# A change to a kernel

A Trainium2 kernel in raw Bass. Each change is traced through the code before it is run; then its result is given, and at the end why.

## The inputs

From the reference program:

~~~python
D_MODEL = 1024
BATCH = 1
SEQ = 256
DEPTH = 2
CHUNK = 64
Q_BLOCK = 128
HEAD_DIM = 64
ROPE_THETA = 10000.0
EPS = 1e-6
A_HEADS = 4
A_VDIM = 2 * HEAD_DIM
B_HEADS = 8
C_CHANNELS = 512
CONV_WIDTH = 31
D_HEADS = 8
LEFT_CHUNKS = 8
BAND_CHUNKS = LEFT_CHUNKS + 1
BAND = BAND_CHUNKS * CHUNK
MAX_REL = 128
D_FF = 2816
N_EXPERTS = 8
TOP_K = 2
D_FF_EXPERT = 3584
N_PAIR = DEPTH // 2
A_QK = A_HEADS * 2 * HEAD_DIM
A_V = A_HEADS * A_VDIM
B_W = B_HEADS * HEAD_DIM
D_W = D_HEADS * HEAD_DIM
EVEN_SPLITS = (A_QK, A_QK, A_V, B_W, B_W, B_W)
ODD_SPLITS = (C_CHANNELS, C_CHANNELS, D_W, D_W, D_W)
EVEN_IN = sum(EVEN_SPLITS)
ODD_IN = sum(ODD_SPLITS)
EVEN_MIX = A_V + B_W
ODD_MIX = C_CHANNELS + D_W
kernel_name = 'hybrid_streaming_diff_stickbreak_conformer_moe'
_drawn_inputs = setup_inputs
def setup_inputs(seed: int = 0) -> dict:
    key = jax.random.key(seed)
    ks = iter(jax.random.split(key, 32))
    nrm = lambda shape, scale: jax.random.normal(next(ks), shape, jnp.float32) * scale
    gain = lambda shape: 1.0 + nrm(shape, 0.02)
    P = N_PAIR
    return {
        'x': nrm((BATCH, SEQ, D_MODEL), 1.0),
        'ev_norm_mix': gain((P, D_MODEL)),
        'ev_w_in': nrm((P, D_MODEL, EVEN_IN), D_MODEL ** -0.5),
        'ev_lambda_q1': nrm((P, HEAD_DIM), 0.1),
        'ev_lambda_k1': nrm((P, HEAD_DIM), 0.1),
        'ev_lambda_q2': nrm((P, HEAD_DIM), 0.1),
        'ev_lambda_k2': nrm((P, HEAD_DIM), 0.1),
        'ev_subln': gain((P, A_VDIM)),
        'ev_w_out': nrm((P, EVEN_MIX, D_MODEL), EVEN_MIX ** -0.5),
        'ev_norm_ffn': gain((P, D_MODEL)),
        'ev_ffn_gate': nrm((P, D_MODEL, D_FF), D_MODEL ** -0.5),
        'ev_ffn_up': nrm((P, D_MODEL, D_FF), D_MODEL ** -0.5),
        'ev_ffn_down': nrm((P, D_FF, D_MODEL), D_FF ** -0.5),
        'od_norm_mix': gain((P, D_MODEL)),
        'od_w_in': nrm((P, D_MODEL, ODD_IN), D_MODEL ** -0.5),
        'od_conv_w': nrm((P, CONV_WIDTH, C_CHANNELS), CONV_WIDTH ** -0.5),
        'od_conv_b': nrm((P, C_CHANNELS), 0.02),
        'od_conv_ln_g': gain((P, C_CHANNELS)),
        'od_conv_ln_b': nrm((P, C_CHANNELS), 0.02),
        'od_rel_bias': nrm((P, D_HEADS, 2 * MAX_REL + 1), 0.2),
        'od_w_out': nrm((P, ODD_MIX, D_MODEL), ODD_MIX ** -0.5),
        'od_norm_ffn': gain((P, D_MODEL)),
        'od_router': nrm((P, D_MODEL, N_EXPERTS), D_MODEL ** -0.5),
        'od_exp_gate': nrm((P, N_EXPERTS, D_MODEL, D_FF_EXPERT), D_MODEL ** -0.5),
        'od_exp_up': nrm((P, N_EXPERTS, D_MODEL, D_FF_EXPERT), D_MODEL ** -0.5),
        'od_exp_down': nrm((P, N_EXPERTS, D_FF_EXPERT, D_MODEL), D_FF_EXPERT ** -0.5),
        'final_norm': gain((D_MODEL,)),
    }
def setup_inputs(seed=0):
    import zlib
    import numpy as np
    out = dict(_drawn_inputs(seed))
    spreads = {}
    factors = {'ev_lambda_q2': 200.0,
     'od_conv_ln_g': 27.496,
     'od_conv_ln_b': 28.6,
     'final_norm': 21.896,
     'ev_subln': 3.483,
     'ev_norm_ffn': 2.814,
     'od_rel_bias': 16.579,
     'od_norm_mix': 6.865,
     'od_conv_b': 4.141,
     'od_norm_ffn': 8.0}
    for name, (base, spread) in spreads.items():
        noise = np.random.default_rng([zlib.crc32(name.encode()), seed]).standard_normal(out[name].shape)
        drawn = base * np.exp(spread * noise) if base else spread * noise
        out[name] = jnp.asarray(drawn.astype(out[name].dtype))
    for name, factor in factors.items():
        out[name] = (out[name] * factor).astype(out[name].dtype)
    return out
~~~

## The kernel

This version passes the check below. Parts that the changes do not touch are left out, as marked.

~~~python
from contextlib import ExitStack
import numpy as np
import concourse.bass as bass
from concourse import mybir
ALU = mybir.AluOpType
ACT = mybir.ActivationFunctionType
AX = mybir.AxisListType.X
F32 = mybir.dt.float32
F32R = mybir.dt.float32r
I32 = mybir.dt.int32
U32 = mybir.dt.uint32
P = 128
SEQ = 256
T = SEQ // P
D = 1024
KD = D // P
C = 512
# ... lines 18 to 21 left out
D_FF = 2816
E_FF = 3584
N_EXP = 8
# ... lines 25 to 32 left out
RAW = 6
RING = 3
HALF = 2048
FFC = D_FF // C
EC = E_FF // C
# ... lines 38 to 41 left out
G_OIN = G_DOWN + D_FF // 256
G_OOUT = G_OIN + 10
# ... lines 44 to 70 stand in the diff
    ang = ang.reshape(T, P, half).transpose(1, 0, 2).reshape(P, T * half)
    c[:, K_COS:K_COS + T * half] = np.cos(ang)
# ... lines 73 to 80 stand in the diff
        def sb(name, shape, dt=F32, at=ctx):
            return at.enter_context(nc.sbuf_tensor(name, shape, dt))
        def sem(name):
            return ctx.enter_context(nc.semaphore(name))
        raw = sb("raw", [P, RAW, HALF])
# ... lines 86 to 99 stand in the diff
            e_lo = sb("e_lo", [P, KD, SEQ], F32R, even)
            with ExitStack() as tmp:
# ... lines 102 to 135 left out
        with ExitStack() as odd:
# ... lines 137 to 158 left out
            o_r = sb("o_r", [P, T, HEADS], F32, odd)
            bn6 = sb("bn6", [P, T, 6], F32, odd)
# ... lines 161 to 208 stand in the diff
        hi_done = sem("hi_done")
        lo_done = sem("lo_done")
        pe_half = sem("pe_half")
        S = {n: sem(n) for n in (
# ... lines 213 to 215 left out
            "lam_sum lam_exp b_z b_ln b_sp b_cum b_w b_pv b_ev mx_tr mx_hi mx_lo op_add "
# ... lines 217 to 223 stand in the diff
        n_ss = [sem(f"n_ss{i}") for i in range(NORMS + 1)]
        n_std = [sem(f"n_std{i}") for i in range(NORMS + 1)]
        n_xn = [sem(f"n_xn{i}") for i in range(NORMS)]
        n_tr = [sem(f"n_tr{i}") for i in range(NORMS)]
# ... lines 228 to 261 left out
        EG = w["od_exp_gate"][0].rearrange("e (k p) n -> p e k n", p=P)
        EU = w["od_exp_up"][0].rearrange("e (k p) n -> p e k n", p=P)
        ED = w["od_exp_down"][0].rearrange("e (b p) n -> p e b n", p=P)
        def expert_src(e, u):
            one = bass.ds(e, 1)
            if u < 4 * EC:
                m, c0, k0 = (EG, EU)[u // 2 % 2], u // 4 * C, u % 2 * 4
                return m[:, one, k0:k0 + 4, c0:c0 + C].rearrange("p e k n -> p (e k) n"), 4
            b0 = 2 * (u - 4 * EC)
            return ED[:, one, b0:b0 + 2, :].rearrange("p e b n -> p (e b) n"), 2
        def gm(j, u):
            return j * JOB + (G_MOE + u)
        block = ctx.enter_context(nc.Block())
        @block.sync
        def _(sp_):
            def load_half(g, s, src, k):
                if not isinstance(g, int) or g >= RAW:
                    sp_.wait_ge(lo_done, g - (RAW - 1))
                    if not isinstance(g, int):
# ... lines 281 to 287 stand in the diff
            for g in range(RAW):
                load_half(g, g % RAW, *static_src(g))
            for i, name in enumerate(("ev_lambda_q1", "ev_lambda_k1", "ev_lambda_q2", "ev_lambda_k2")):
                sp_.dma_start(lam_in[:, i, :], w[name].broadcast_to([P, HD])).then_inc(S["lam_ld"], 16)
            sp_.dma_start(subln[:], w["ev_subln"].broadcast_to([P, P])).then_inc(S["sub_in"], 16)
            for g in range(RAW, G_OIN + RAW):
                load_half(g, g % RAW, *static_src(g))
            sp_.wait_ge(S["f_add"], 4)
            for r0, rn, name in ((0, TAPS, "od_conv_w"), (TAPS, 1, "od_conv_b"),
                                 (TAPS + 1, 1, "od_conv_ln_g"), (TAPS + 2, 1, "od_conv_ln_b")):
                src = w[name][0] if rn > 1 else w[name]
                sp_.dma_start(conv_row[r0:r0 + rn, :], src).then_inc(S["crow_in"], 16)
            sp_.dma_start(rel_in[:], w["od_rel_bias"][0]).then_inc(S["rel_ld"], 16)
            sp_.wait_ge(S["rel_rv"], 2)
            sp_.dma_start(rel_dram.ap(), rel_rev[:]).then_inc(S["rel_st"], 16)
            sp_.wait_ge(S["rel_st"], 16)
            hankel = bass.AP(rel_dram, 0, [[1, P], [3 * P, HEADS], [1, SEQ]])
            sp_.dma_start(bias[:], hankel).then_inc(S["bias_in"], 16)
            for g in range(G_OIN + RAW, G_MOE):
                load_half(g, g % RAW, *static_src(g))
            for u in range(RAW):
                load_half(G_MOE + u, (G_MOE + u) % RAW, *expert_src(0, u))
# ... lines 310 to 329 stand in the diff
            def link(ins):
                chain[0] += 1
                ins.then_inc(S["act_chain"], 1)
                act.wait_ge(S["act_chain"], chain[0])
            def hi(g, s, landed):
                act.wait_ge(raw_in[s], landed)
                if not isinstance(g, int) or g >= RING:
                    act.wait_ge(pe_half, g - (RING - 1))
                r = (s % RING)
                act.copy(whi[:, r, :], raw[:, s, :]).then_inc(hi_done, 1)
# ... lines 340 to 451 left out
            for t in range(T):
# ... lines 453 to 455 left out
                for s in range(HEADS):
                    src = ps[:, 0 if t == 0 else 2:, :].rearrange("p b c -> p (b c)")[:, s * n_k:(s + 1) * n_k]
# ... lines 458 to 470 left out
            act.copy(o_hi[:, 0:4, :], cv[:]).then_inc(S["c_hi"], 1)
# ... lines 472 to 475 left out
            for g in range(G_OOUT, G_MOE):
# ... lines 477 to 528 stand in the diff
            chain = [0]
            def link(ins):
                chain[0] += 1
                ins.then_inc(S["dve_chain"], 1)
                dve.wait_ge(S["dve_chain"], chain[0])
            def lo(g, s):
                dve.wait_ge(hi_done, g + 1)
                r = s % RING
                dve.tensor_tensor(wlo[:, r, :], raw[:, s, :], whi[:, r, :].bitcast(F32),
                                  ALU.subtract).then_inc(lo_done, 1)
            def lo_static(g):
                lo(g, g % RAW)
            def norm_rstd(n, junk):
                for t in range(T):
                    dve.tensor_tensor_reduce(out=junk[:, t, :], in0=x[:, t, :], in1=x[:, t, :], scale=1.0,
                                             scalar=0.0, op0=ALU.mult, op1=ALU.add,
                                             accum_out=ss[:, n, t:t + 1]).then_inc(n_ss[n], 1)
                dve.wait_ge(n_std[n], 1)
                link(dve.reciprocal(rstd[:, n, :], std[:, n, :]))
# ... lines 548 to 760 left out
            dve.tensor_tensor(o_lo[:, 0:4, :], cv[:], o_hi[:, 0:4, :].bitcast(F32), ALU.subtract).then_inc(S["c_lo"], 1)
            for t in range(T):
                dve.wait_ge(S["od_hi"], t + 1)
                tt = slice(t * P, (t + 1) * P)
                dve.tensor_tensor(o_lo[:, 4:8, tt], ps[:, 4 + t, :].rearrange("p (k s) -> p k s", k=4),
                                  o_hi[:, 4:8, tt].bitcast(F32), ALU.subtract).then_inc(S["od_lo"], 1)
            for g in range(G_OOUT, G_MOE):
                lo_static(g + RING)
                q = g - G_OOUT
                if q % 2:
                    n = q // 2
                    dve.wait_ge(pe_half, g + 1)
                    residual(n, (2 * n, 2 * n + 1), S["oo_add"])
# ... lines 774 to 786 stand in the diff
            link(dve.tensor_copy(logit[:], ps[:, 0:T, 0:N_EXP]))
# ... lines 788 to 790 left out
            for t in range(T):
                last = dve.max_index(topi[:, t, :], top[:, t, :], logit[:, t, :])
# ... lines 793 to 799 stand in the diff
            link(last)
            dve.tensor_tensor(sel[:], hot[:, :, 0, :], hot[:, :, 1, :], ALU.add).then_inc(S["sel_s"], 1)
            dve.wait_ge(S["g_exp"], 2)
# ... lines 803 to 809 stand in the diff
            for t in range(T):
                last = dve.scalar_tensor_tensor(out=comb[:, t, 0:N_EXP], in0=hot[:, t, 1, :], scalar=gate[:, t, 2:3],
# ... lines 812 to 814 left out
            dve.wait_ge(S["cnt_mm"], 1)
            for t in range(T):
                last = dve.scalar_tensor_tensor(out=slot[:, t, 0:N_EXP], in0=ps[:, 2 + t, 0:N_EXP], scalar=1.0,
# ... lines 818 to 892 stand in the diff
            def mm3(dst, a_hi, a_lo, b_hi, b_lo, start, stop):
                pe.matmul(dst, a_hi, b_hi, start=start, stop=False)
                pe.matmul(dst, a_hi, b_lo, start=False, stop=False)
                return pe.matmul(dst, a_lo, b_hi, start=False, stop=stop)
            def half_cols(g, r, a_hi, a_lo, k0, kn, banks, wd, start, stop, rows):
                pe.wait_ge(lo_done, g + 1)
                bh, bl = cols_view(whi[:, r, :], kn), cols_view(wlo[:, r, :], kn)
                for t, rs in enumerate(rows):
                    for k in range(kn):
                        last = mm3(ps[:, banks[t], 0:wd], a_hi[:, k0 + k, rs], a_lo[:, k0 + k, rs],
                                   bh[:, k, :], bl[:, k, :], start and k == 0, stop and k == kn - 1)
                last.then_inc(pe_half, 1)
            def half_rows(g, r, a_hi, a_lo, b0, banks, first, final, rows):
                pe.wait_ge(lo_done, g + 1)
                bh, bl = cols_view(whi[:, r, :], 2), cols_view(wlo[:, r, :], 2)
                for t, rs in enumerate(rows):
                    for k in range(2):
                        for h in range(2):
                            hs = slice(h * C, (h + 1) * C)
                            last = mm3(ps[:, banks[t][h], :], a_hi[:, b0 + k, rs], a_lo[:, b0 + k, rs],
                                       bh[:, k, hs], bl[:, k, hs], first and k == 0, final and k == 1)
                last.then_inc(pe_half, 1)
            BOTH = [slice(0, P), slice(P, SEQ)]
            def turn4(dst_bank, src_of, done, n=4):
                for i in range(n):
                    last = pe.transpose(ps[:, dst_bank, i * P:(i + 1) * P], src_of(i), ident)
                last.then_inc(done, 1)
            def norm_turn(n):
                for b in range(2 * T):
# ... lines 922 to 928 stand in the diff
            pe.wait_ge(n_lo[0], 2 * T)
# ... lines 930 to 938 left out
            for i in range(8):
# ... lines 940 to 942 left out
                c0 = (0, C, 3 * C, 4 * C)[part]
# ... lines 944 to 946 left out
            def scores(t, kT, extra, done):
                n_k = P * (t + 1)
                per = C // n_k
                for b in range(HEADS // per):
                    bank = (0 if t == 0 else 2) + b
# ... lines 952 to 1105 left out
            for b2 in range(2):
                for b in range(2):
                    for t in range(T):
                        blk = 2 * b2 + b
# ... lines 1110 to 1123 left out
            pe.wait_ge(S["r_lo_s"], 1)
# ... lines 1125 to 1129 left out
            last.then_inc(S["r_mm"], 1)
            pe.wait_ge(S["sel_s"], 1)
            lexc = cst[:, K_LEXC:K_LEXC + P]
            pe.matmul(ps[:, 2, 0:N_EXP], lexc, sel[:, 0, :], start=True, stop=True)
            pe.matmul(ps[:, 3, 0:N_EXP], ones, sel[:, 0, :], start=True, stop=False)
# ... lines 1135 to 1193 stand in the diff
        'od_w_out', 'od_norm_ffn', 'od_router', 'od_exp_gate', 'od_exp_up', 'od_exp_down', 'final_norm']
# ... lines 1195 to 1209 left out
~~~

## The check

Each version is built for the chip and then run in the instruction-level simulator with its race detector on. The run must end, and the outputs must be finite and agree with the reference within bounds. A version can fail by a data race, a semaphore race, a deadlock, NaN or inf, wrong values, a read of memory that it has not written, or a refusal by the build. The simulator fills memory that was never written with NaN and refuses most reads of bytes that still belong to an earlier tile.

## Change 1, to the kernel above

~~~diff
--- before.py
+++ after.py
@@ -44,27 +44,26 @@
 G_MOE = G_OOUT + 4
 JOB = 6 * EC
 assert JOB % RAW == 0 and JOB % RING == 0 and G_MOE % RING == 0
-OVERFLOW = 3
-JOBS = N_EXP + OVERFLOW
-K_IDENT, K_NTRI, K_DMASK, K_LEXC, K_ONES, K_IOTA, K_NONES = (P * i for i in range(7))
-K_IOTA8 = P * 7
-K_COS = K_IOTA8 + 8
+LEAD = 2
+K_IDENT, K_IOTA, K_IOTA8 = 0, P, 3 * P
+K_KEPT = K_IOTA8 + 8
+K_NTRI, K_DMASK, K_LEXC, K_ONES, K_NONES, K_FLIP, K_ROW = (P * i for i in range(7))
+K_COL = K_ROW + P
+K_COS = K_COL + SEQ
 K_SIN = K_COS + T * 32
-K_ROW = K_SIN + T * 32
-K_COL = K_ROW + P
-K_FLIP = K_COL + SEQ
-K_ALL = K_FLIP + P
+K_ALL = K_SIN + T * 32
 def constants():
-    c = np.zeros((P, K_ALL), np.float32)
+    kept, c = np.zeros((P, K_KEPT), np.float32), np.zeros((P, K_ALL), np.float32)
     p, i = np.arange(P)[:, None], np.arange(P)[None, :]
-    c[:, K_IDENT:K_IDENT + P] = p == i
+    kept[:, K_IDENT:K_IDENT + P] = p == i
+    kept[:, K_IOTA:K_IOTA + SEQ] = np.arange(SEQ)
+    kept[:, K_IOTA8:K_IOTA8 + 8] = np.arange(8)
     c[:, K_NTRI:K_NTRI + P] = np.where(p >= i, -1.0, 0.0)
     c[:, K_DMASK:K_DMASK + P] = np.where(p >= i, NEG, 0.0)
     c[:, K_LEXC:K_LEXC + P] = p < i
     c[:, K_ONES:K_ONES + P] = 1.0
-    c[:, K_IOTA:K_IOTA + P] = i
     c[:, K_NONES:K_NONES + P] = -1.0
-    c[:, K_IOTA8:K_IOTA8 + 8] = np.arange(8)
+    c[:, K_FLIP:K_FLIP + P] = p + i == P - 1
     half = HD // 2
     freq = (np.float32(10000.0) ** (-np.arange(half, dtype=np.float32) * np.float32(2.0) / np.float32(HD)))
     ang = np.arange(SEQ, dtype=np.float32)[:, None] * freq.astype(np.float32)[None, :]
@@ -73,8 +72,7 @@
     c[:, K_SIN:K_SIN + T * half] = np.sin(ang)
     c[:, K_ROW:K_ROW + P] = i < CHUNK
     c[:, K_COL:K_COL + SEQ] = np.where(np.arange(SEQ) >= SEQ - CHUNK, NEG, 0.0)
-    c[:, K_FLIP:K_FLIP + P] = p + i == P - 1
-    return c
+    return np.concatenate([kept, c], axis=1)
 def trunk(nc, w, out):
     ctx = ExitStack()
     with ctx:
@@ -86,14 +84,16 @@
         whi = sb("whi", [P, RING, HALF], F32R)
         wlo = sb("wlo", [P, RING, HALF], F32R)
         x = sb("x", [P, T, D])
-        cst = sb("cst", [P, K_ALL])
+        kept = sb("kept", [P, K_KEPT])
         gains_row = sb("gains_row", [4 * KD, P])
         gains = sb("gains", [P, 4, KD])
         ss = sb("ss", [P, 5, T])
         std = sb("std", [P, 5, T])
         rstd = sb("rstd", [P, 5, T])
         eps = sb("eps", [P, 1])
-        ident = cst[:, K_IDENT:K_IDENT + P]
+        ident = kept[:, K_IDENT:K_IDENT + P]
+        layers = ExitStack()
+        cst = sb("cst", [P, K_ALL], F32, layers)
         ones = cst[:, K_ONES:K_ONES + P]
         with ExitStack() as even:
             e_hi = sb("e_hi", [P, KD, SEQ], F32R, even)
@@ -161,48 +161,43 @@
             bn2 = sb("bn2", [P, T, 2], F32, odd)
             bsd = sb("bsd", [P, T], F32, odd)
             brs = sb("brs", [P, T], F32, odd)
+        layers.close()
         with ExitStack() as moe:
             with ExitStack() as tmp:
+                sb("cst_still", [P, K_ALL], F32, tmp)
                 m_hi = sb("m_hi", [P, KD, SEQ], F32R, tmp)
                 m_lo = sb("m_lo", [P, KD, SEQ], F32R, tmp)
+                m_full = sb("m_full", [P, 2 * T, C], F32, tmp)
+                m_xn = sb("m_xn", [P, T, D], F32, tmp)
+                gain_row = sb("gain_row", [P, D], F32, tmp)
+                router = sb("router", [P, KD, N_EXP], F32, tmp)
+                r_hi = sb("r_hi", [P, KD, N_EXP], F32R, tmp)
+                r_lo = sb("r_lo", [P, KD, N_EXP], F32R, tmp)
+                logit = sb("logit", [P, T, N_EXP], F32, tmp)
+                top = sb("top", [P, T, 8], F32, tmp)
+                topi = sb("topi", [P, T, 8], U32, tmp)
+                topf = sb("topf", [P, T, 8], F32, tmp)
+                gate = sb("gate", [P, T, 4], F32, tmp)
+                hot = sb("hot", [P, T, 2, N_EXP], F32, tmp)
+                sel = sb("sel", [P, T, N_EXP], F32, tmp)
             with ExitStack() as tmp:
-                ea_hi = sb("ea_hi", [P, E_FF // P, P], F32R, tmp)
-                ea_lo = sb("ea_lo", [P, E_FF // P, P], F32R, tmp)
-            sb("moe_tmp", [P, 2 * E_FF], F32, moe)
+                ea_hi = sb("ea_hi", [P, E_FF // P, SEQ], F32R, tmp)
+                ea_lo = sb("ea_lo", [P, E_FF // P, SEQ], F32R, tmp)
             with ExitStack() as tmp:
-                m_full = sb("m_full", [P, 2 * T, C], F32, tmp)
-            with ExitStack() as tmp:
-                y_hi = sb("y_hi", [P, D], F32R, tmp)
-                y_lo = sb("y_lo", [P, D], F32R, tmp)
-            sb("moe_tmp2", [P, 2 * D], F32, moe)
-            m_xn = sb("m_xn", [P, T, D], F32, moe)
-            h_hi = sb("h_hi", [P, T, D], F32R, moe)
-            h_lo = sb("h_lo", [P, T, D], F32R, moe)
-            g_hi = sb("g_hi", [P, KD, P], F32R, moe)
-            g_lo = sb("g_lo", [P, KD, P], F32R, moe)
-            e_s = sb("e_s", [P, C], F32, moe)
-            e_a = sb("e_a", [P, C], F32, moe)
-            gain_row = sb("gain_row", [P, D], F32, moe)
-            router = sb("router", [P, KD, N_EXP], F32, moe)
-            r_hi = sb("r_hi", [P, KD, N_EXP], F32R, moe)
-            r_lo = sb("r_lo", [P, KD, N_EXP], F32R, moe)
-            pick = sb("pick", [P, T, P], F32, moe)
-            pick_r = sb("pick_r", [P, T, P], F32R, moe)
-            put_r = sb("put_r", [P, T, P], F32R, moe)
-            logit = sb("logit", [P, T, N_EXP], F32, moe)
-            top = sb("top", [P, T, 8], F32, moe)
-            topi = sb("topi", [P, T, 8], U32, moe)
-            topf = sb("topf", [P, T, 8], F32, moe)
-            gate = sb("gate", [P, T, 4], F32, moe)
-            hot = sb("hot", [P, T, 2, N_EXP], F32, moe)
-            sel = sb("sel", [P, T, N_EXP], F32, moe)
-            comb = sb("comb", [P, T, JOBS + 1], F32, moe)
-            slot = sb("slot", [P, T, JOBS + 1], F32, moe)
-            over = sb("over", [P, 4, N_EXP], F32, moe)
-            over_w = sb("over_w", [P, OVERFLOW, N_EXP], F32, moe)
-            over_t = sb("over_t", [P, OVERFLOW, 6, N_EXP], F32, moe)
-            jobs_f = sb("jobs_f", [P, 16], F32, moe)
-            jobs_i = sb("jobs_i", [P, 16], I32, moe)
+                fin_x = sb("fin_x", [P, T, D], F32, tmp)
+            sb("moe_tmp", [P, 4 * E_FF], F32, moe)
+            y_hi = sb("y_hi", [P, D], F32R, moe)
+            y_lo = sb("y_lo", [P, D], F32R, moe)
+            h_all = sb("h_all", [P, T, D], F32, moe)
+            g_hi = sb("g_hi", [P, KD, SEQ], F32R, moe)
+            g_lo = sb("g_lo", [P, KD, SEQ], F32R, moe)
+            e_a = sb("e_a", [P, 2, C], F32, moe)
+            pick = sb("pick", [P, T, SEQ], F32, moe)
+            put_r = sb("put_r", [P, 2, T, P], F32R, moe)
+            comb = sb("comb", [P, T, N_EXP], F32, moe)
+            slot = sb("slot", [P, T, N_EXP + 1], F32, moe)
+            over_f = sb("over_f", [P, 16], F32, moe)
+            over_i = sb("over_i", [P, 16], I32, moe)
         ps = ctx.enter_context(nc.psum_tensor("ps", [P, 8, C], F32))
         rel_dram = nc.dram_tensor("rel_scratch", (HEADS, 3 * P), F32, kind="Internal")
         raw_in = [sem(f"raw_in{s}") for s in range(RAW)]
@@ -217,7 +212,7 @@
             "f_silu f_gfree f_ufree f_tr f_hi f_lo f_add "
             "oi_ev u_mul u_tr u_ev cw_tr cw_ev conv_step conv_done ct_tr ct_bn ct_sd cn_done cb_tr c_act c_hi c_lo "
             "rel_rv ot_tr ot_ev o_sc o_mx o_ex o_tr o_tev o_pv o_norm od_tr od_hi od_lo oo_add uz "
-            "h_full h_hi_s h_lo_s r_hi_s r_lo_s r_mm cnt_mm sel_s route g_exp pk pk_r ga_mm ga_hi ga_lo pt_mm pt_ev "
+            "h_full r_hi_s r_lo_s r_mm cnt_mm sel_s route g_exp pk ga_mm ga_hi ga_lo pt_mm pt_ev "
             "e_silu e_ufree e_tr e_hi e_lo y_hi_s y_lo_s sc_mm sc_add fin_n load_turn dve_chain act_chain final_ok "
         ).split()}
         NORMS = 4
@@ -281,7 +276,8 @@
                         sp_.sem_inc(S["load_turn"], 1)
                 sp_.dma_start(cols_view(raw[:, s, :], k), src).then_inc(raw_in[s], 16)
             sp_.dma_start(x[:], w["x"][0].rearrange("(t p) d -> p t d", p=P)).then_inc(S["x_in"], 16)
-            sp_.dma_start(cst[:], w["cst"]).then_inc(S["cst_in"], 16)
+            sp_.dma_start(kept[:], w["cst"][:, 0:K_KEPT]).then_inc(S["cst_in"], 16)
+            sp_.dma_start(cst[:], w["cst"][:, K_KEPT:K_KEPT + K_ALL]).then_inc(S["cst_in"], 16)
             for i, name in enumerate(("ev_norm_mix", "ev_norm_ffn", "od_norm_mix", "od_norm_ffn")):
                 sp_.dma_start(gains_row[i * KD:(i + 1) * KD, :],
                               w[name][0].rearrange("(k p) -> k p", p=P)).then_inc(S["row_in"], 16)
@@ -310,20 +306,34 @@
             sp_.wait_ge(S["oo_add"], 4)
             sp_.dma_start(gain_row[:], w["od_norm_ffn"].broadcast_to([P, D])).then_inc(S["grow_in"], 16)
             sp_.dma_start(router[:], w["od_router"][0].rearrange("(k p) e -> p k e", p=P)).then_inc(S["router_in"], 16)
-            sp_.wait_ge(S["h_full"], 2)
-            sp_.dma_start(gain_row[:], w["final_norm"].rearrange("(a d) -> a d", a=1).broadcast_to([P, D])).then_inc(S["fin_in"], 16)
-            sp_.wait_ge(S["route"], 1)
-            njobs = sp_.value_load(jobs_i[0:1, JOBS + 1:JOBS + 2], min_val=N_EXP, max_val=JOBS)
-            with sp_.Fori(0, njobs) as j:
-                e = sp_.value_load(jobs_i[0:1, bass.ds(j, 1)], min_val=0, max_val=N_EXP - 1)
-                for u in range(RAW, JOB):
-                    load_half(gm(j, u), (G_MOE + u) % RAW, *expert_src(e, u))
-                e2 = sp_.value_load(jobs_i[0:1, bass.ds(j + 1, 1)], min_val=0, max_val=N_EXP - 1)
-                for u in range(RAW):
-                    load_half(gm(j, JOB + u), (G_MOE + u) % RAW, *expert_src(e2, u))
+            def load_rest(j, e, u0, u1):
+                for u in range(u0, u1):
+                    load_half(gm(j, u), (G_MOE + u) % RAW, *expert_src(e, u % JOB))
+            with sp_.Fori(0, N_EXP - 1) as j:
+                load_rest(j, j, RAW, JOB)
+                load_rest(j, j + 1, JOB, JOB + RAW)
+            load_rest(N_EXP - 1, N_EXP - 1, RAW, JOB)
+            load_rest(N_EXP - 1, 0, JOB, JOB + RAW - 1)
+            sp_.wait_ge(S["ga_mm"], 4 * (N_EXP + 1))
+            sp_.dma_start(h_all[:, 0, :], w["final_norm"].rearrange("(a d) -> a d", a=1).broadcast_to([P, D])).then_inc(S["fin_in"], 16)
+            for s in range(RAW):
+                n_loads = (G_MOE + N_EXP * JOB + RAW - 2 - s) // RAW + 1
+                sp_.wait_ge(raw_in[s], 16 * n_loads)
             sp_.wait_ge(S["final_ok"], 2)
-            sp_.dma_start(out[0].rearrange("(t p) d -> p t d", p=P), m_xn[:]).then_inc(S["out_st"], 16)
+            sp_.dma_start(out[0].rearrange("(t p) d -> p t d", p=P), fin_x[:]).then_inc(S["out_st"], 16)
             sp_.wait_ge(S["out_st"], 16)
+        def place(n, r):
+            return ((2, 6)[r % 2], 0) if n == 2 else ((4, 6)[r // 2], r % 2 * (C // 2))
+        TILE_OF = lambda n, r: r // 2 if n == 2 else 0
+        COL_OF = lambda n, r: r % 2 * C + (0 if n == 2 else r // 2 * (C // 2))
+        WIDE = lambda n: n * (C // 2)
+        def by_tiles(eng, many, body):
+            with eng.If(many > 0):
+                body(2)
+            with eng.Else():
+                body(1)
+        def many_of(eng, e):
+            return eng.value_load(over_i[0:1, bass.ds(e, 1)], min_val=0, max_val=1)
         @block.scalar
         def _(act):
             chain = [0]
@@ -477,52 +487,61 @@
                 hi_static(g + RING)
             norm_std(3)
             norm_hi(3)
-            for t in range(T):
-                act.wait_ge(S["h_full"], t + 1)
-                act.copy(h_hi[:, t, :], m_xn[:, t, :]).then_inc(S["h_hi_s"], 1)
             act.wait_ge(S["router_in"], 16)
             act.copy(r_hi[:], router[:]).then_inc(S["r_hi_s"], 1)
             act.wait_ge(S["g_exp"], 1)
             act.activation(gate[:, :, 1], gate[:, :, 0], ACT.Exp).then_inc(S["g_exp"], 1)
-            def pick_round(i):
-                act.wait_ge(S["pk"], i + 1)
-                act.copy(pick_r[:], pick[:]).then_inc(S["pk_r"], 1)
-            def gather_hi(i):
-                for h in range(2):
-                    act.wait_ge(S["ga_mm"], 2 * i + (h + 1))
-                    act.copy(g_hi[:, 4 * h:4 * h + 4, :],
-                             ps[:, 7 - 2 * h, :].rearrange("p (k s) -> p k s", k=4)).then_inc(S["ga_hi"], 1)
-            pick_round(0)
-            gather_hi(0)
+            def gather_hi(i, n):
+                for r in range(4):
+                    act.wait_ge(S["ga_mm"], 4 * i + (r + 1 if n == 2 else 4))
+                    if r >= 2:
+                        act.wait_ge(S["ga_lo"], 4 * i + (r - 1))
+                    c0 = 0 if n == 2 else r // 2 * SEQ
+                    act.copy(g_hi[:, 2 * r:2 * r + 2, 0:n * P],
+                             ps[:, 2 + r % 2, c0:c0 + 2 * n * P].rearrange("p (k s) -> p k s", k=2)).then_inc(S["ga_hi"], 1)
+            def step(j, u, n):
+                hi(gm(j, u + RING), (G_MOE + u + RING) % RAW, 16 * (JOB // RAW) * j + 16 * ((G_MOE + u + RING) // RAW + 1))
+                if u == 3:
+                    act.wait_ge(S["pt_mm"], j + 1)
+                    act.copy(put_r[:], ps[:, 6, :].rearrange("p (n t s) -> p n t s", n=2, t=T)).then_inc(S["pt_ev"], 1)
+                c = u // 4 if u < 4 * EC else EC
+                if u % 4 == 1 and c <= EC and u <= 4 * EC + 1:
+                    if c or not isinstance(j, int):
+                        act.wait_ge(S["e_tr"], EC * j + c)
+                    if c < EC:
+                        act.wait_ge(pe_half, gm(j, u + 1))
+                        for t in range(n):
+                            last = act.activation(e_a[:, t, :], ps[:, t, :], ACT.Silu)
+                        last.then_inc(S["e_silu"], 1)
+                    if c:
+                        b0 = 0 if c == EC else 4
+                        for t in range(n):
+                            last = act.copy(ea_hi[:, 4 * c - 4:4 * c, t * P:(t + 1) * P],
+                                            ps[:, b0 + t, :].rearrange("p (k s) -> p k s", k=4))
+                        last.then_inc(S["e_hi"], 1)
+            def steps(j, us, n):
+                for u in us:
+                    step(j, u, n)
+            def outputs_hi(j, n):
+                for r in range(4):
+                    t, c0, wd = TILE_OF(n, r), COL_OF(n, r), WIDE(n)
+                    act.wait_ge(pe_half, gm(j, JOB))
+                    if n == 2 and r >= 2:
+                        act.wait_ge(S["sc_mm"], 8 * j + 2 * (r - 1))
+                    if n == 1 and r >= 2:
+                        act.wait_ge(S["y_lo_s"], 4 * j + (r - 1))
+                    act.copy(y_hi[:, c0:c0 + wd], ps[:, (6, 4)[t] + c0 // C, c0 % C:c0 % C + wd]).then_inc(S["y_hi_s"], 1)
             act.wait_ge(S["route"], 1)
-            njobs = act.value_load(jobs_i[0:1, JOBS + 1:JOBS + 2], min_val=N_EXP, max_val=JOBS)
-            with act.Fori(0, njobs) as j:
-                def e_hi_evac(c):
-                    act.wait_ge(S["e_tr"], EC * j + (c + 1))
-                    act.copy(ea_hi[:, 4 * c:4 * c + 4, :],
-                             ps[:, 2, :].rearrange("p (k s) -> p k s", k=4)).then_inc(S["e_hi"], 1)
-                for u in range(JOB):
-                    g = gm(j, u + RING)
-                    hi(g, (G_MOE + u + RING) % RAW, 16 * (JOB // RAW) * j + 16 * ((G_MOE + u + RING) // RAW + 1))
-                    if u == 2:
-                        act.wait_ge(S["pt_mm"], j + 1)
-                        act.copy(put_r[:], ps[:, 7, 0:SEQ].rearrange("p (t s) -> p t s", t=T)).then_inc(S["pt_ev"], 1)
-                    if u < 4 * EC and u % 4 == 1:
-                        c = u // 4
-                        act.wait_ge(pe_half, gm(j, u + 1))
-                        if c:
-                            act.wait_ge(S["e_ufree"], EC * j + c)
-                        act.activation(e_s[:], ps[:, 0, :], ACT.Silu).then_inc(S["e_silu"], 1)
-                        if c:
-                            e_hi_evac(c - 1)
-                    if u == 4 * EC + 1:
-                        e_hi_evac(EC - 1)
-                    if u == 4 * EC + 2:
-                        pick_round(j + 1)
-                    if u == 4 * EC + 5:
-                        gather_hi(j + 1)
-                act.wait_ge(pe_half, gm(j, JOB))
-                act.copy(y_hi[:], ps[:, 3:5, :].rearrange("p b c -> p (b c)")).then_inc(S["y_hi_s"], 1)
+            many = many_of(act, 0)
+            by_tiles(act, many, lambda n: gather_hi(0, n))
+            by_tiles(act, many, lambda n: steps(0, range(LEAD), n))
+            with act.Fori(0, N_EXP) as j:
+                many, many2 = many_of(act, j), many_of(act, j + 1)
+                by_tiles(act, many, lambda n: steps(j, range(LEAD, 4 * EC), n))
+                by_tiles(act, many2, lambda n: gather_hi(j + 1, n))
+                by_tiles(act, many, lambda n: steps(j, range(4 * EC, JOB), n))
+                by_tiles(act, many, lambda n: outputs_hi(j, n))
+                by_tiles(act, many2, lambda n: steps(j + 1, range(LEAD), n))
             norm_std(4)
         @block.vector
         def _(dve):
@@ -774,13 +793,8 @@
             dve.wait_ge(S["oo_add"], 4)
             norm(3)
             dve.wait_ge(S["grow_in"], 16)
-            dve.wait_ge(n_tr[3], 2 * T)
-            for t in range(T):
-                dve.tensor_tensor(m_xn[:, t, :], m_xn[:, t, :], gain_row[:], ALU.mult).then_inc(S["h_full"], 1)
-            for t in range(T):
-                dve.wait_ge(S["h_hi_s"], t + 1)
-                dve.tensor_tensor(h_lo[:, t, :], m_xn[:, t, :], h_hi[:, t, :].bitcast(F32),
-                                  ALU.subtract).then_inc(S["h_lo_s"], 1)
+            for t in range(T):
+                dve.tensor_tensor(h_all[:, t, :], m_xn[:, t, :], gain_row[:], ALU.mult).then_inc(S["h_full"], 1)
             dve.wait_ge(S["r_hi_s"], 1)
             dve.tensor_tensor(r_lo[:], router[:], r_hi[:].bitcast(F32), ALU.subtract).then_inc(S["r_lo_s"], 1)
             dve.wait_ge(S["r_mm"], 1)
@@ -793,7 +807,7 @@
             link(last)
             link(dve.tensor_copy(topf[:], topi[:]))
             dve.tensor_tensor(gate[:, :, 0], top[:, :, 1], top[:, :, 0], ALU.subtract).then_inc(S["g_exp"], 1)
-            iota8 = cst[:, K_IOTA8:K_IOTA8 + 8]
+            iota8 = kept[:, K_IOTA8:K_IOTA8 + 8]
             for t in range(T):
                 for c in range(2):
                     last = dve.tensor_scalar(hot[:, t, c, :], iota8, topf[:, t, c:c + 1], None, ALU.is_equal)
@@ -803,7 +817,6 @@
             link(dve.tensor_scalar(gate[:, :, 2], gate[:, :, 1], 1.0, None, ALU.add))
             link(dve.reciprocal(gate[:, :, 3], gate[:, :, 2]))
             link(dve.tensor_tensor(gate[:, :, 2], gate[:, :, 1], gate[:, :, 3], ALU.mult))
-            link(dve.memset(comb[:], 0.0))
             for t in range(T):
                 last = dve.tensor_scalar(comb[:, t, 0:N_EXP], hot[:, t, 0, :], gate[:, t, 3:4], None, ALU.mult)
             link(last)
@@ -818,75 +831,84 @@
                                                 in1=sel[:, t, :], op0=ALU.add, op1=ALU.mult)
             link(last)
             link(dve.tensor_scalar(slot[:, :, 0:N_EXP], slot[:, :, 0:N_EXP], -1.0, None, ALU.add))
-            link(dve.tensor_scalar(over[:, 0, :], ps[:, 4, 0:N_EXP], float(P), None, ALU.is_gt))
-            link(dve.memset(over[:, 2, :], 0.0))
-            link(dve.tensor_tensor_scan(over[:, 1, :], over[:, 0, :], over[:, 2, :], 0.0, ALU.add, ALU.add))
-            link(dve.tensor_tensor(over[:, 3, :], over[:, 1, :], over[:, 0, :], ALU.mult))
-            link(dve.memset(jobs_f[:], 0.0))
-            link(dve.tensor_copy(jobs_f[:, 0:N_EXP], iota8))
-            link(dve.tensor_scalar(jobs_f[:, JOBS + 1:JOBS + 2], over[:, 1, N_EXP - 1:N_EXP], float(N_EXP), None, ALU.add))
-            for k in range(OVERFLOW):
-                link(dve.tensor_scalar(over_w[:, k, :], over[:, 3, :], float(k + 1), None, ALU.is_equal))
-                for i in range(5):
-                    src = (iota8, comb[:, 0, 0:N_EXP], comb[:, 1, 0:N_EXP], slot[:, 0, 0:N_EXP], slot[:, 1, 0:N_EXP])[i]
-                    last = dve.tensor_tensor(over_t[:, k, i, :], src, over_w[:, k, :], ALU.mult)
-                link(last)
-                dve.tensor_reduce(jobs_f[:, N_EXP + k:N_EXP + k + 1], over_t[:, k, 0, :], AX, ALU.add)
-                dve.tensor_reduce(comb[:, :, N_EXP + k], over_t[:, k, 1:3, :], AX, ALU.add)
-                link(dve.tensor_reduce(slot[:, :, N_EXP + k], over_t[:, k, 3:5, :], AX, ALU.add))
-            link(dve.tensor_scalar(slot[:, :, N_EXP:JOBS], slot[:, :, N_EXP:JOBS], -float(P), None, ALU.add))
+            link(dve.memset(over_f[:], 0.0))
+            link(dve.tensor_scalar(over_f[:, 0:N_EXP], ps[:, 4, 0:N_EXP], float(P), None, ALU.is_gt))
+            link(dve.tensor_copy(over_i[:], over_f[:]))
             def make_pick(i):
                 for t in range(T):
-                    last = dve.tensor_scalar(pick[:, t, :], cst[:, K_IOTA:K_IOTA + P], slot[:, t, bass.ds(i, 1)],
+                    last = dve.tensor_scalar(pick[:, t, :], kept[:, K_IOTA:K_IOTA + SEQ], slot[:, t, bass.ds(i, 1)],
                                              None, ALU.is_equal)
                 last.then_inc(S["pk"], 1)
-            def gather_lo(i):
-                for h in range(2):
-                    dve.wait_ge(S["ga_hi"], 2 * i + (h + 1))
-                    dve.tensor_tensor(g_lo[:, 4 * h:4 * h + 4, :], ps[:, 7 - 2 * h, :].rearrange("p (k s) -> p k s", k=4),
-                                      g_hi[:, 4 * h:4 * h + 4, :].bitcast(F32), ALU.subtract).then_inc(S["ga_lo"], 1)
-            dve.tensor_copy(jobs_i[:], jobs_f[:]).then_inc(S["route"], 1)
+            def gather_lo(i, n):
+                for r in range(4):
+                    dve.wait_ge(S["ga_hi"], 4 * i + (r + 1))
+                    c0 = 0 if n == 2 else r // 2 * SEQ
+                    rs = slice(2 * r, 2 * r + 2)
+                    dve.tensor_tensor(g_lo[:, rs, 0:n * P], ps[:, 2 + r % 2, c0:c0 + 2 * n * P].rearrange("p (k s) -> p k s", k=2),
+                                      g_hi[:, rs, 0:n * P].bitcast(F32), ALU.subtract).then_inc(S["ga_lo"], 1)
+            def step(j, u, n):
+                lo(gm(j, u + RING), (G_MOE + u + RING) % RAW)
+                c = u // 4 if u < 4 * EC else EC
+                if u % 4 == 1 and c and u <= 4 * EC + 1:
+                    dve.wait_ge(S["e_hi"], EC * j + c)
+                    b0 = 0 if c == EC else 4
+                    for t in range(n):
+                        blk, tt = slice(4 * c - 4, 4 * c), slice(t * P, (t + 1) * P)
+                        last = dve.tensor_tensor(ea_lo[:, blk, tt], ps[:, b0 + t, :].rearrange("p (k s) -> p k s", k=4),
+                                                 ea_hi[:, blk, tt].bitcast(F32), ALU.subtract)
+                    last.then_inc(S["e_lo"], 1)
+                if u < 4 * EC and u % 4 == 3:
+                    dve.wait_ge(pe_half, gm(j, u + 1))
+                    dve.wait_ge(S["e_silu"], EC * j + (c + 1))
+                    for t in range(n):
+                        last = dve.tensor_tensor(e_a[:, t, :], ps[:, 2 + t, :], e_a[:, t, :], ALU.mult)
+                    last.then_inc(S["e_ufree"], 1)
+                if u == 8:
+                    dve.wait_ge(S["pt_mm"], j + 1)
+                    make_pick(j + 1)
+            def steps(j, us, n):
+                for u in us:
+                    step(j, u, n)
+            def outputs_lo(j, n):
+                for r in range(4):
+                    t, c0, wd = TILE_OF(n, r), COL_OF(n, r), WIDE(n)
+                    dve.wait_ge(S["y_hi_s"], 4 * j + (r + 1))
+                    dve.tensor_tensor(y_lo[:, c0:c0 + wd], ps[:, (6, 4)[t] + c0 // C, c0 % C:c0 % C + wd],
+                                      y_hi[:, c0:c0 + wd].bitcast(F32), ALU.subtract).then_inc(S["y_lo_s"], 1)
+                    if n == 2 and r >= 1:
+                        add_piece(j, n, r - 1)
+            def add_piece(j, n, r):
+                c0, wd = COL_OF(n, r), WIDE(n)
+                for t in range(T):
+                    dve.wait_ge(S["sc_mm"], 8 * j + (2 * r + t + 1 if n == 2 else 4 * (r // 2) + 4))
+                    bank, b0 = place(n, r)
+                    dve.scalar_tensor_tensor(out=x[:, t, c0:c0 + wd], in0=ps[:, bank + t, b0:b0 + wd],
+                                             scalar=comb[:, t, bass.ds(j, 1)], in1=x[:, t, c0:c0 + wd],
+                                             op0=ALU.mult, op1=ALU.add).then_inc(S["sc_add"], 1)
+            dve.drain().then_inc(S["sc_add"], 1)
             make_pick(0)
-            gather_lo(0)
+            dve.drain().then_inc(S["route"], 1)
             dve.wait_ge(S["route"], 1)
-            njobs = dve.value_load(jobs_i[0:1, JOBS + 1:JOBS + 2], min_val=N_EXP, max_val=JOBS)
-            with dve.Fori(0, njobs) as j:
-                def e_lo_evac(c):
-                    dve.wait_ge(S["e_hi"], EC * j + (c + 1))
-                    dve.tensor_tensor(ea_lo[:, 4 * c:4 * c + 4, :], ps[:, 2, :].rearrange("p (k s) -> p k s", k=4),
-                                      ea_hi[:, 4 * c:4 * c + 4, :].bitcast(F32), ALU.subtract).then_inc(S["e_lo"], 1)
-                for u in range(JOB):
-                    lo(gm(j, u + RING), (G_MOE + u + RING) % RAW)
-                    if u < 4 * EC and u % 4 == 1 and u > 1:
-                        e_lo_evac(u // 4 - 1)
-                    if u < 4 * EC and u % 4 == 3:
-                        c = u // 4
-                        dve.wait_ge(pe_half, gm(j, u + 1))
-                        dve.wait_ge(S["e_silu"], EC * j + (c + 1))
-                        if c:
-                            dve.wait_ge(S["e_tr"], EC * j + c)
-                        dve.tensor_tensor(e_a[:], ps[:, 1, :], e_s[:], ALU.mult).then_inc(S["e_ufree"], 1)
-                    if u == 4 * EC + 1:
-                        e_lo_evac(EC - 1)
-                        dve.wait_ge(S["pk_r"], j + 1)
-                        make_pick(j + 1)
-                    if u == 4 * EC + 5:
-                        gather_lo(j + 1)
-                dve.wait_ge(S["y_hi_s"], j + 1)
-                dve.tensor_tensor(y_lo[:], ps[:, 3:5, :].rearrange("p b c -> p (b c)"), y_hi[:].bitcast(F32),
-                                  ALU.subtract).then_inc(S["y_lo_s"], 1)
-                for i in range(4):
-                    t, h = i // 2, i % 2
-                    dve.wait_ge(S["sc_mm"], 4 * j + (i + 1))
-                    dve.scalar_tensor_tensor(out=x[:, t, h * C:(h + 1) * C], in0=ps[:, 5 + h, :],
-                                             scalar=comb[:, t, bass.ds(j, 1)], in1=x[:, t, h * C:(h + 1) * C],
-                                             op0=ALU.mult, op1=ALU.add).then_inc(S["sc_add"], 1)
+            many = many_of(dve, 0)
+            by_tiles(dve, many, lambda n: gather_lo(0, n))
+            by_tiles(dve, many, lambda n: steps(0, range(LEAD), n))
+            with dve.Fori(0, N_EXP) as j:
+                many, many2 = many_of(dve, j), many_of(dve, j + 1)
+                by_tiles(dve, many, lambda n: steps(j, range(LEAD, 4 * EC), n))
+                by_tiles(dve, many2, lambda n: gather_lo(j + 1, n))
+                by_tiles(dve, many, lambda n: steps(j, range(4 * EC, JOB), n))
+                by_tiles(dve, many, lambda n: outputs_lo(j, n))
+                by_tiles(dve, many2, lambda n: steps(j + 1, range(LEAD), n))
+                def add_rest(n):
+                    for r in range(3 if n == 2 else 0, 4):
+                        add_piece(j, n, r)
+                by_tiles(dve, many, add_rest)
             dve.drain().then_inc(S["fin_n"], 1)
             dve.wait_ge(S["fin_n"], 1)
-            norm_rstd(4, m_xn)
+            norm_rstd(4, fin_x)
             dve.wait_ge(S["fin_in"], 16)
             for t in range(T):
-                dve.scalar_tensor_tensor(out=m_xn[:, t, :], in0=x[:, t, :], scalar=rstd[:, 4, t:t + 1], in1=gain_row[:],
+                dve.scalar_tensor_tensor(out=fin_x[:, t, :], in0=x[:, t, :], scalar=rstd[:, 4, t:t + 1], in1=h_all[:, 0, :],
                                          op0=ALU.mult, op1=ALU.mult).then_inc(S["final_ok"], 1)
         @block.tensor
         def _(pe):
@@ -922,7 +944,7 @@
                     t, h = b // 2, b % 2
                     pe.wait_ge(n_xn[n], t + 1)
                     turn4(4 + b, lambda i: XN[n][:, t, (4 * h + i) * P:(4 * h + i + 1) * P], n_tr[n])
-            pe.wait_ge(S["cst_in"], 16)
+            pe.wait_ge(S["cst_in"], 32)
             pe.wait_ge(S["row_in"], 64)
             pe.transpose(ps[:, 0, 0:4 * KD], gains_row[:], ident[0:4 * KD, 0:4 * KD]).then_inc(S["gains_tr"], 1)
             norm_turn(0)
@@ -1135,59 +1157,80 @@
             pe.matmul(ps[:, 3, 0:N_EXP], lexc, sel[:, 1, :], start=False, stop=True)
             pe.matmul(ps[:, 4, 0:N_EXP], ones, sel[:, 0, :], start=True, stop=False)
             pe.matmul(ps[:, 4, 0:N_EXP], ones, sel[:, 1, :], start=False, stop=True).then_inc(S["cnt_mm"], 1)
-            def gather(i):
-                pe.wait_ge(S["pk_r"], i + 1)
-                for h in range(2):
-                    for c in range(4):
-                        dst = ps[:, 7 - 2 * h, c * P:(c + 1) * P]
-                        cs = slice((4 * h + c) * P, (4 * h + c + 1) * P)
+            def gather(i, n):
+                pe.wait_ge(S["pk"], i + 1)
+                for r in range(4):
+                    if n == 2 and r >= 2:
+                        pe.wait_ge(S["ga_lo"], 4 * i + (r - 1))
+                    c0 = 0 if n == 2 else r // 2 * SEQ
+                    for c in range(2):
                         for t in range(T):
-                            pe.matmul(dst, h_hi[:, t, cs], pick_r[:, t, :], start=t == 0, stop=False)
-                            last = pe.matmul(dst, h_lo[:, t, cs], pick_r[:, t, :], start=False, stop=t == T - 1)
+                            last = pe.matmul(ps[:, 2 + r % 2, c0 + c * n * P:c0 + (c + 1) * n * P],
+                                             h_all[:, t, (2 * r + c) * P:(2 * r + c + 1) * P], pick[:, t, 0:n * P],
+                                             start=t == 0, stop=t == T - 1)
                     last.then_inc(S["ga_mm"], 1)
-            pe.wait_ge(S["h_lo_s"], T)
-            gather(0)
-            pe.wait_ge(S["route"], 1)
-            njobs = pe.value_load(jobs_i[0:1, JOBS + 1:JOBS + 2], min_val=N_EXP, max_val=JOBS)
-            ONE = [slice(0, P)]
-            with pe.Fori(0, njobs) as j:
-                pe.wait_ge(S["ga_lo"], 2 * j + 2)
-                for u in range(JOB):
+            def halves(j, us, n):
+                rows = [slice(t * P, (t + 1) * P) for t in range(n)]
+                for u in us:
                     g, r = gm(j, u), (G_MOE + u) % RING
+                    c, up = u // 4, u // 2 % 2
                     if u < 4 * EC:
-                        c, up = u // 4, u // 2 % 2
                         if u % 4 == 0 and c:
                             pe.wait_ge(S["e_silu"], EC * j + c)
                         if u % 4 == 2 and c:
                             pe.wait_ge(S["e_ufree"], EC * j + c)
-                        half_cols(g, r, g_hi, g_lo, u % 2 * 4, 4, (up,), C, u % 2 == 0, u % 2 == 1, ONE)
+                        half_cols(g, r, g_hi, g_lo, u % 2 * 4, 4, (2 * up, 2 * up + 1), C, u % 2 == 0, u % 2 == 1, rows)
                     else:
                         v = u - 4 * EC
-                        pe.wait_ge(S["e_lo"], EC * j + (v // 2 + 1))
-                        half_rows(g, r, ea_hi, ea_lo, 2 * v, ((3, 4),), v == 0, v == 2 * EC - 1, ONE)
-                    if u == 1:
-                        for t in range(T):
-                            last = pe.transpose(ps[:, 7, t * P:(t + 1) * P], pick[:, t, :], ident)
+                        pe.wait_ge(S["e_lo"], EC * j + (max(v // 2 + 1, EC - 1) if v == 0 else v // 2 + 1))
+                        half_rows(g, r, ea_hi, ea_lo, 2 * v, ((6, 7), (4, 5)), v == 0, v == 2 * EC - 1, rows)
+                    if u == 3:
+                        pe.wait_ge(S["sc_add"], 8 * j + 1)
+                        for n_ in range(2):
+                            for t in range(T):
+                                last = pe.transpose(ps[:, 6, (n_ * T + t) * P:(n_ * T + t + 1) * P],
+                                                    pick[:, t, n_ * P:(n_ + 1) * P], ident)
                         last.then_inc(S["pt_mm"], 1)
-                    if (u < 4 * EC and u % 4 == 1 and u > 1) or u == 4 * EC + 1:
-                        c = (u - 4) // 4 if u < 4 * EC else EC - 1
-                        pe.wait_ge(S["e_ufree"], EC * j + (c + 1))
-                        if c:
-                            pe.wait_ge(S["e_lo"], EC * j + c)
-                        turn4(2, lambda i: e_a[:, i * P:(i + 1) * P], S["e_tr"])
-                    if u == 4 * EC + 4:
-                        pe.wait_ge(S["pt_ev"], j + 1)
-                        gather(j + 1)
-                pe.wait_ge(S["y_lo_s"], j + 1)
-                for i in range(4):
-                    t, h = i // 2, i % 2
-                    if i >= 2:
-                        pe.wait_ge(S["sc_add"], 4 * j + (i - 1))
-                    if i == 0:
-                        pe.wait_ge(S["ga_lo"], 2 * j + 4)
-                    hs = slice(h * C, (h + 1) * C)
-                    pe.matmul(ps[:, 5 + h, :], put_r[:, t, :], y_hi[:, hs], start=True, stop=False)
-                    pe.matmul(ps[:, 5 + h, :], put_r[:, t, :], y_lo[:, hs], start=False, stop=True).then_inc(S["sc_mm"], 1)
+                    if u % 4 == 1 and (4 < u < 4 * EC or u == 4 * EC + 1):
+                        c = min(c, EC)
+                        pe.wait_ge(S["e_ufree"], EC * j + c)
+                        if c > 1:
+                            pe.wait_ge(S["e_lo"], EC * j + (c - 1))
+                        for t in range(n):
+                            for i in range(4):
+                                last = pe.transpose(ps[:, (0 if c == EC else 4) + t, i * P:(i + 1) * P],
+                                                    e_a[:, t, i * P:(i + 1) * P], ident)
+                        last.then_inc(S["e_tr"], 1)
+            def scatter(j, n):
+                pe.wait_ge(S["pt_ev"], j + 1)
+                for r in range(4):
+                    tile, c0, wd = TILE_OF(n, r), COL_OF(n, r), WIDE(n)
+                    bank, b0 = place(n, r)
+                    pe.wait_ge(S["y_lo_s"], 4 * j + (4 if n == 1 and r >= 2 else 2 if n == 2 and r == 1 else r + 1))
+                    if n == 2 and r >= 2:
+                        pe.wait_ge(S["sc_add"], 8 * j + (2 * r - 1))
+                    for t in range(T):
+                        pe.matmul(ps[:, bank + t, b0:b0 + wd], put_r[:, tile, t, :], y_hi[:, c0:c0 + wd],
+                                  start=True, stop=False)
+                        pe.matmul(ps[:, bank + t, b0:b0 + wd], put_r[:, tile, t, :], y_lo[:, c0:c0 + wd],
+                                  start=False, stop=True).then_inc(S["sc_mm"], 1)
+                if n == 2:
+                    pe.wait_ge(S["sc_add"], 8 * j + 9)
+            pe.wait_ge(S["h_full"], T)
+            pe.wait_ge(S["route"], 1)
+            many = many_of(pe, 0)
+            by_tiles(pe, many, lambda n: gather(0, n))
+            pe.wait_ge(S["ga_lo"], 4)
+            by_tiles(pe, many, lambda n: halves(0, range(LEAD), n))
+            with pe.Fori(0, N_EXP) as j:
+                many, many2 = many_of(pe, j), many_of(pe, j + 1)
+                by_tiles(pe, many, lambda n: halves(j, range(LEAD, 4 * EC), n))
+                pe.wait_ge(S["e_ufree"], EC * j + EC)
+                by_tiles(pe, many2, lambda n: gather(j + 1, n))
+                by_tiles(pe, many, lambda n: halves(j, range(4 * EC, JOB), n))
+                pe.wait_ge(S["ga_lo"], 4 * j + 8)
+                by_tiles(pe, many2, lambda n: halves(j + 1, range(LEAD), n))
+                by_tiles(pe, many, lambda n: scatter(j, n))
 _INS = ['x', 'ev_norm_mix', 'ev_w_in', 'ev_lambda_q1', 'ev_lambda_k1', 'ev_lambda_q2', 'ev_lambda_k2',
         'ev_subln', 'ev_w_out', 'ev_norm_ffn', 'ev_ffn_gate', 'ev_ffn_up', 'ev_ffn_down',
         'od_norm_mix', 'od_w_in', 'od_conv_w', 'od_conv_b', 'od_conv_ln_g', 'od_conv_ln_b', 'od_rel_bias',
~~~

### Trace

1. Hunks in order.
- Constants: `kept` (ident, 256-wide iota, iota8; 392 floats) is split from `cst` (1280 floats); `LEAD = 2`.
- `cst` moves under `layers`; `cst_still`, `m_*`, router buffers, `ea_*` and `fin_x` overlay `moe_tmp`; new `h_all`, `over_f`, `over_i`; `g_*` and `pick` widen to 256.
- Semaphores `h_hi_s`, `h_lo_s`, `pk_r` go; `cst_in` counts two DMAs.
- Sync: fixed loop over 8 experts; `final_norm` lands in `h_all[:, 0, :]`.
- ACT, DVE, PE: each job branches on `many` (n = 1 or 2 tiles); all eight banks are reassigned.

2. SBUF bytes per partition. Fixed part: 49152 + 2×24576 + 8192 + 1568 + 512 + 128 + 124 = 108828. MoE part: `moe_tmp` 57344, y 8192, `h_all` 8192, g 16384, `e_a` 4096, `pick` 2048, `put_r` 2048, small 264 = 98568. The total is 207396 against about 212992 usable. `ea_hi` plus `ea_lo` is 2×28×256×4 = 57344, exactly `moe_tmp`. The first overlay is about 43 KB and fits inside it. The earlier phases grow by 6688 − 6176 = 512 bytes; their buffers are left out.

3. `cst_in`. PE waits for 32, the full count of both DMAs. No other waiter appears in the printed lines.

4. Overlay. Can `ea_hi` overwrite `cst` early? Its first write, at u = 5 of job 0, follows ACT's wait on `route`, raised by a DVE drain after `cnt_mm`. `fin_x` is written after `fin_n`, which follows the last `sc_mm`, and so the last PE read of `ea_*`; the Trainium skill, "TensorE: Matmul & The Clock Gate", states that matmuls finish in program order.

5. Removed waits. The `n_tr[3]` wait guarded the in-place multiply of `m_xn`; the result now goes to `h_all`, so that overwrite is gone. The order between the write of `m_xn` and this read lies in `norm(3)`, which is left out. The memset of `comb` is not needed, since `comb[:, t, 0:N_EXP]` is now the whole tensor and `tensor_scalar` writes it.

6. Index 8. At j = 7, `many_of(…, 8)` reads `over_i[8]`, which is 0 from `memset(over_f)` and the copy. `make_pick(8)` reads `slot[:, t, 8]`. No printed line writes that column, and lines 812 to 814, just before the `slot` code, are left out, so this stays open. The job-8 data feeds only banks 0 and 1 and `e_a`, never `x`.

7. Loads. The last load is gm(7, 46) = gm(8, 4). ACT's last `hi` is `steps(8, range(2))` at u = 1, which is gm(8, 4) too. `n_loads` uses G_MOE + 336 + 4, the same index. The `final_norm` DMA waits `ga_mm` ≥ 36 = 9 gathers × 4, the last read of `h_all`.

8. Gather, banks 2 and 3. `gather(0)` follows `route`, after the `slot` reads. `gather(j+1)` follows `e_ufree` ≥ 7j+7, the last DVE read of those banks. For n = 2, round 2 reuses bank 2 after `ga_lo` ≥ 4i+1. For n = 1, ACT waits for all four rounds, and its round 2 waits `ga_lo` ≥ 4i+1, so ACT and DVE never share a bank. Each group completes its two matmuls before the next `start`, so cleared bits harm nothing. The operands are F32 in SBUF with at most 256 output columns. `pick` is rewritten at u = 8 after `pt_mm` ≥ j+1, which comes after both PE readers.

9. Gate and up. Transposes run at u = 5, 9, …, 25 and 29, seven per job, matching ACT's wait 7j+c. Silu overwrites `e_a` only after that wait. Bank 4+t is rewritten after `e_lo` ≥ 7j+c−1; for c = 1 the wait at u = 3, `sc_add` ≥ 8j+1 (baseline 1 from the drain), covers the previous scatter reads and bank 6. At u = 29 banks 0 and 1 are written after `e_ufree` ≥ 7j+7, which follows the last Silu. Is there a cycle? ACT step 5 needs `e_tr` 1, PE needs `e_ufree` 1, and DVE step 3 gives it after `lo` of gm(j, 6), using half 3 and Silu 0. The chain advances.

10. Down projection. v = 0 waits `e_lo` ≥ 7j+6, freeing banks 4 and 5. It also follows `e_hi`, raised by a later ACT instruction than the `put_r` copy out of bank 6 at u = 3, with `e_tr` waits between them. v = 12 waits 7j+7, which frees banks 0 and 1 before `halves(j+1, 0..1)`. Those halves need `lo` of gm(j, 42) and gm(j, 43), produced in steps 39 and 40, before `outputs_hi` can block.

11. Scatter, n = 1. ACT reads banks 6, 7, 6, 7, with rounds 2 and 3 waiting `y_lo_s` 1 and 2. PE writes banks 4 and 5 for r = 0, 1, and banks 6 and 7 only after `y_lo_s` ≥ 4j+4. DVE waits `sc_mm` 4, then 8, so each bank is complete when read. Columns are 0, 512, 256, 768, each 256 wide, covering 1024.

12. Scatter, n = 2. r = 0 goes to banks 2, 3 (free since `ga_lo` ≥ 4j+8); r = 1 goes to 6, 7 after `y_lo_s` 2. ACT overwrites `y_hi[0:512]` after `sc_mm` 8j+2 and the other half after 8j+4. r = 2 waits `sc_add` ≥ 8j+3 and r = 3 waits 8j+5, the adds of r = 0 and r = 1. Do the two DVE adds on the same columns of `x` race? The second waits on `sc_mm` of a matmul that waited for the first add, so they are ordered. The closing wait 8j+9 needs DVE's `steps(j+1)`, whose halves PE has already run; it then frees banks 2, 3 for u = 2.

13. Values. A count above 128 selects n = 2, and slots 0 to 255 match the 256-wide iota. Unselected tokens hold −1 and give zero rows in `pick` and zero columns in `put_r`. Both branches raise 4 `ga_*`, 7 `e_*`, 4 `y_*` and 8 `sc_*` increments, so the counts are the same on either path.

14. Weighing. No printed line gives a certain fault. Open points, in the order met, are the builder's handling of `If`/`Else` inside `Fori` on three engines, an unseen waiter on `cst_in`, and the writer of `slot[:, t, 8]`; the last two depend on code that is left out. The riskiest visible access is the reuse of banks 2 and 3 in the n = 2 scatter, closed by `pe.wait_ge(S["sc_add"], 8 * j + (2 * r - 1))` and the final `8 * j + 9`. The version is expected to pass.

Verdict before the run: it passes the check (chance of passing: 62 in 100).

### Result

The version passed the check.

## Why change 1 passed

A near version failed with a data race:

~~~text
PsumBankConflict: PSUM bank conflict (core 0): Activation READ(ps) and the earlier PE WRITE(ps) both use PSUM bank 2, partitions 0-31, and nothing orders them: the earlier instruction is PE instruction #2016 and engine Activation is only synchronized with PE instructions through #2008.
Prior Instruction I-5450 :  PE Matmult out=[dt.float32@ps_set+1408:[[4096, 128], [1, 128]]] in=[dt.float32@pick_set+256:[[512, 128], [1, 128]], dt.float32@h_all_set+1664:[[2048, 128], [1, 128]]] start_tensor_calc=False stop_tensor_calc=True tile_size=(128, 128) tile_position=(0, 0)  update:S[ga_mm]++1
[cut]
~~~

From that version to this one:

~~~diff
--- before.py
+++ after.py
@@ -326,5 +326,5 @@
             return ((2, 6)[r % 2], 0) if n == 2 else ((4, 6)[r // 2], r % 2 * (C // 2))
         TILE_OF = lambda n, r: r // 2 if n == 2 else 0
-        COL_OF = lambda n, r: r % 2 * C if n == 2 else r * (C // 2)
+        COL_OF = lambda n, r: r % 2 * C + (0 if n == 2 else r // 2 * (C // 2))
         WIDE = lambda n: n * (C // 2)
         def by_tiles(eng, many, body):
@@ -494,5 +494,7 @@
             def gather_hi(i, n):
                 for r in range(4):
-                    act.wait_ge(S["ga_mm"], 4 * i + (r + 1))
+                    act.wait_ge(S["ga_mm"], 4 * i + (r + 1 if n == 2 else 4))
+                    if r >= 2:
+                        act.wait_ge(S["ga_lo"], 4 * i + (r - 1))
                     c0 = 0 if n == 2 else r // 2 * SEQ
                     act.copy(g_hi[:, 2 * r:2 * r + 2, 0:n * P],
@@ -527,4 +529,6 @@
                     if n == 2 and r >= 2:
                         act.wait_ge(S["sc_mm"], 8 * j + 2 * (r - 1))
+                    if n == 1 and r >= 2:
+                        act.wait_ge(S["y_lo_s"], 4 * j + (r - 1))
                     act.copy(y_hi[:, c0:c0 + wd], ps[:, (6, 4)[t] + c0 // C, c0 % C:c0 % C + wd]).then_inc(S["y_hi_s"], 1)
             act.wait_ge(S["route"], 1)
@@ -877,5 +881,5 @@
                 c0, wd = COL_OF(n, r), WIDE(n)
                 for t in range(T):
-                    dve.wait_ge(S["sc_mm"], 8 * j + (2 * r + t + 1))
+                    dve.wait_ge(S["sc_mm"], 8 * j + (2 * r + t + 1 if n == 2 else 4 * (r // 2) + 4))
                     bank, b0 = place(n, r)
                     dve.scalar_tensor_tensor(out=x[:, t, c0:c0 + wd], in0=ps[:, bank + t, b0:b0 + wd],
~~~

The tightest place is the one-tile gather, where four rounds share two banks. In `gather`, round r writes bank `2 + r % 2` at column `c0 = r // 2 * SEQ`, and PE waits on `ga_lo` between rounds only when `n == 2`. With n = 1, round 2 therefore writes bank 2 right behind round 1.

The near version had `act.wait_ge(S["ga_mm"], 4 * i + (r + 1))`, so ACT could read bank 2 after round 0 while round 2 was still unordered. The message fits: I-5450 reads `pick_set` and `h_all_set`, updates `ga_mm`, and writes `ps_set+1408` = 2×512 + 384. Column 384 with width 128 is round 2, c = 1, n = 1. The printed part does not give the ACT instruction; it is likely the round-0 copy into `g_hi`, columns 0 to 255, disjoint from that write.

The rule is in the Trainium skill, "PSUM — Partial Sum Buffer": two engines on one bank and quadrant collide even at different columns, reads included. The message agrees.

This version waits `4 * i + (r + 1 if n == 2 else 4)`, so all four rounds finish first. The added `ga_lo` wait at `4 * i + (r - 1)` keeps ACT's round 2 off DVE's round-0 read; its removal alone is not run.

On a chip. No chip run of this version is shown, and a pass in the simulator leaves that open.

The trace in hindsight. Step 8 decided it: "For n = 1, ACT waits for all four rounds" is the wait the near version lacked. One detail of step 6 is too narrow: at j = 7 `gather(j + 1, n)` also puts the job-8 data into banks 2 and 3, and from there it goes into `g_hi` and `g_lo`, though it still never reaches `x`. Step 14 ranked the n = 2 scatter as riskiest, while the near failure lay in the n = 1 gather. Steps 2, 3, 5 and 6 rested on left-out lines, and step 14 on unknown builder behaviour. The pass settles that the space fits and that `If`/`Else` inside `Fori` builds, and, for the simulator only, that no `cst_in` waiter is flagged and that reading `slot` column 8 neither is refused nor spoils the output. The result does not print which branches these inputs took.

To carry over. When a narrower branch packs several matmul rounds into different columns of one PSUM bank, check that the reader waits for the last round writing that bank, and that ACT and DVE reads of that bank are ordered too.
